# A change to a kernel

A Trainium2 kernel in Tile for eight cores. Each change is traced through the code before it is run; then its result is given, and at the end why.

## The inputs

From the reference program:

~~~python
D_MODEL = 1024
BATCH = 1
SEQ = 512
DEPTH = 2
N_MIXERS = 4
EXPAND = 2
D_INNER = EXPAND * D_MODEL
NORM_EPS = 1e-6
ROPE_THETA = 10000.0
Q_BLOCK = 128
A_HEADS = 16
A_HEAD_DIM = D_INNER // A_HEADS
A_IDX_HEADS = 16
A_IDX_DIM = 64
A_TOPK_MAX = 256
A_SPLITS = (A_HEADS * A_HEAD_DIM, A_HEAD_DIM, A_HEAD_DIM, A_IDX_HEADS * A_IDX_DIM, A_IDX_DIM, A_IDX_HEADS, D_INNER)
B_HEADS = 16
B_HEAD_DIM = D_INNER // B_HEADS
B_CONFIGS = ((128, 1), (512, 4), (2048, 16))
C_HEADS = 8
C_QK_DIM = D_MODEL // C_HEADS
C_V_DIM = D_INNER // C_HEADS
C_CHUNK = 128
C_SPLITS = (C_HEADS * C_QK_DIM, C_HEADS * C_QK_DIM, D_INNER, D_INNER)
D_HEADS = 16
D_K_DIM = D_INNER // D_HEADS
D_V_DIM = D_INNER // D_HEADS
D_CHUNK = 64
kernel_name = "hybrid_dsa_dilated_retnet_hgrn2_trunk"
_drawn_inputs = setup_float32
def setup_float32(seed: int = 0) -> dict:
    key = jax.random.key(0)
    ks = jax.random.split(key, 13)
    a_cols = sum(A_SPLITS)
    c_cols = sum(C_SPLITS)
    na, nb_, nc, nd = (_n_layers_of(m) for m in range(N_MIXERS))
    def w(k, shape, fan_in):
        return jax.random.normal(k, shape, jnp.float32) * (fan_in ** -0.5)
    return {
        "x": jax.random.normal(ks[0], (BATCH, SEQ, D_MODEL), jnp.float32),
        "norm_g": 1.0 + 0.02 * jax.random.normal(ks[1], (DEPTH, D_MODEL), jnp.float32),
        "final_g": 1.0 + 0.02 * jax.random.normal(ks[2], (D_MODEL,), jnp.float32),
        "a_w_in": w(ks[3], (na, D_MODEL, a_cols), D_MODEL),
        "a_w_out": w(ks[4], (na, D_INNER, D_MODEL), D_INNER),
        "b_w_in": w(ks[5], (nb_, D_MODEL, 4 * D_INNER), D_MODEL),
        "b_w_out": w(ks[6], (nb_, D_INNER, D_MODEL), D_INNER),
        "c_w_in": w(ks[7], (nc, D_MODEL, c_cols), D_MODEL),
        "c_w_out": w(ks[8], (nc, D_INNER, D_MODEL), D_INNER),
        "d_w_in": w(ks[9], (nd, D_MODEL, 4 * D_INNER), D_MODEL),
        "d_w_out": w(ks[10], (nd, D_INNER, D_MODEL), D_INNER),
        "hgrn_lb_logits": 0.5 * jax.random.normal(ks[11], (DEPTH, D_INNER), jnp.float32),
    }
def setup_float32(seed=0):
    import zlib
    import numpy as np
    out = dict(_drawn_inputs(seed))
    spreads = {}
    factors = {'norm_g': 4.63, 'final_g': 2.786}
    for name, (base, spread) in spreads.items():
        noise = np.random.default_rng([zlib.crc32(name.encode()), seed]).standard_normal(out[name].shape)
        drawn = base * np.exp(spread * noise) if base else spread * noise
        out[name] = __import__('jax').numpy.asarray(drawn.astype(out[name].dtype))
    for name, factor in factors.items():
        out[name] = (out[name] * factor).astype(out[name].dtype)
    return out
def setup_inputs():
    return {k: jnp.asarray(v).astype(jnp.bfloat16) for k, v in setup_float32(0).items()}
~~~

## The kernel

This version passes the check below. Parts that the changes do not touch are left out, as marked.

~~~python
import numpy as np
import ml_dtypes
import concourse.bass as bass
from concourse import mybir
from concourse.libnrt import ArmIdentity
from concourse.kernels.custom_comms.operand import get_peer_info
F32 = mybir.dt.float32
F16 = mybir.dt.float16
BF = mybir.dt.bfloat16
ALU = mybir.AluOpType
ACT = mybir.ActivationFunctionType
AX = mybir.AxisListType
G = [list(range(8))]
ET = mybir.EngineType
ENG = {ET.PE, ET.Activation, ET.DVE, ET.Pool}
NR = 5
WS = 1024.0
def input_shard_spec():
    return {}
def _tables():
    f = (10000.0 ** (-np.arange(0, 128, 2) / 128.0)).astype(np.float32)
    t = np.arange(512).astype(np.float32)
    ang = (t[:, None] * f[None, :]).astype(np.float32)
    c = np.cos(ang.astype(np.float64)).astype(np.float32)
    s = np.sin(ang.astype(np.float64)).astype(np.float32)
    ci, si = c[:, ::2] / WS, s[:, ::2] / WS
    own = np.zeros((8, 64, 244), np.float32)
    qrot = np.zeros((8, 128, 2, 64), np.float32)
# ... lines 29 to 79 left out
def kernel(tc, ins, outs):
    nc = tc.nc
    V, S, P, T, Q = nc.vector, nc.scalar, nc.gpsimd, nc.tensor, nc.sync
# ... lines 83 to 89 left out
    with tc.sbuf_pool(name="sb", bufs=1) as sb, tc.sbuf_pool(name="wk", bufs=2) as wk, \
            tc.psum_pool(name="ps", bufs=6) as ps, tc.psum_pool(name="pacc", bufs=2) as pacc:
        def bank(shape=(128, 512), dt=F32, name="p"):
            return ps.tile(list(shape), dt, tag="p", name=name)
        def abank(shape=(128, 512), dt=F32, name="o"):
            return pacc.tile(list(shape), dt, tag="o", name=name)
        share = {"fa0": "xin", "fa1": "xin1x", "wikf": "sz1x", "q1": "wq", "q2": "wz", "sz1": "zz", "th": "iqrot", "hgd0": "sqj", "hgd1": "wiqf",
                 "sz": "xT", "Sr": "iqd", "Sl": "xin", "hgF": "iqb", "h2s": "hs", "Sm": "iqa", "Sa": "iqb", "below": "iqb", "r1": "sz1x", "rz": "iqr", "fo": "xo",
                 "cs": "qd", "vT1": "qst", "v1": "zd", "htok": "wq", "h2": "zz", "zh": "iqa", "th1": "sz1x", "poz": "iqr", "qh10": "kall", "pTa": "xin1", "pTb": "wkv",
                 "m0": "wik", "m1": "wikh", "m2": "wikl", "xg": "xoh", "e00": "xoh", "e01": "iqh", "e10": "iql", "e11": "vall",
                 "qh00": "W2", "qh11": "kc", "oz10": "mb", "oz11": "cm",
                 "self_": "wiq", "qsw": "iqr", "iqp": "wiqh", "iqsw": "xin", "qr": "wiql", "oz": "wiq", "b1": "zst"}
        def st(shape, dt, name):
            return sb.tile(list(shape), dt, name=name, tag=share.get(name, name))
        def gate(tile_ap, dep_ap):
            P.tensor_copy(tile_ap, dep_ap)
        idb = st([128, 128], BF, "idb")
# ... lines 107 to 118 left out
        wq = st([128, 8, 256], BF, "wq")
        wz = st([128, 8, 256], BF, "wz")
        S.dma_start_transpose(out=gT[:].unsqueeze(1), in_=ins["norm_g"][:, :].rearrange("l (k p) -> (l k) p", p=128))
        pid = Q.partition_id()
        own_x = x.rearrange("(i c) d -> c i d", c=8)[bass.ds(pid, 1), :, :].rearrange("c i d -> (c i) d")
# ... lines 124 to 140 left out
        wrm = st([128, 512], F16, "wrm")
        def warm(n):
            pw = bank()
            for _ in range(n):
                T.matmul(pw[:], ones16[:], wrm[:], start=True, stop=True)
# ... lines 146 to 154 left out
        wiql = st([128, 8, 128], F16, "wiql")
        wiqf = st([128, 8, 128], F32, "wiqf")
        wikf = st([128, 8, 80], F32, "wikf")
        wikh = st([128, 8, 80], F16, "wikh")
        wikl = st([128, 8, 80], F16, "wikl")
        with tc.manual_schedule(engines=ENG | {ET.SP}):
            P.memset(ones16[:], 1.0)
            P.memset(wrm[:], 0.0)
            P.memset(mhalf[:], -0.5)
            P.memset(onesf[:], 1.0)
            P.memset(onesb[:], 1.0)
            warm(11)
            pxo = bank([128, 8, 64], BF)
            for k in range(8):
                T.transpose(pxo[:, k, :], xo[:, k * 128:(k + 1) * 128], idb[0:64, 0:64])
            warm(3)
            V.tensor_copy(gf[:].rearrange("p l k -> p (l k)"), gT[:])
            V.tensor_scalar(gs[:], gf[:, 0, :], WS, None, ALU.mult)
            hf = (slice(0, 4), slice(4, 8))
            for e in hf:
                for t in range(2):
                    V.tensor_tensor(wiqf[:, e, :].rearrange("p k (t h j) -> p k t h j", t=2, h=2)[:, :, t, :, :],
                                    wiq[:, e, :].rearrange("p k (h t j) -> p k t h j", h=2, t=2)[:, :, t, :, :],
                                    gs[:, e].unsqueeze(2).unsqueeze(3).to_broadcast([128, 4, 2, 32]), ALU.mult)
                S.copy(wiqh[:, e, :], wiqf[:, e, :])
            S.copy(xoT[:], pxo[:])
            S.activation(sq[:], xo[:], ACT.Square, accum_out=ssq[:])
            for e in hf:
                V.tensor_tensor(wiql[:, e, :], wiqf[:, e, :], wiqh[:, e, :], ALU.subtract)
            V.tensor_scalar(ms[:], ssq[:], 1.0 / 1024, 1e-6, ALU.mult, ALU.add)
            P.tensor_copy(idf[:], idb[0:64, 0:64])
            P.tensor_copy(id16[:], idb[:])
            P.tensor_tensor(rst[:], ms[:], mhalf[0:64, :], ALU.pow)
            V.tensor_tensor(wikf[:], wik[:], gs[:].unsqueeze(2).to_broadcast([128, 8, 80]), ALU.mult)
            V.tensor_copy(wikh[:], wikf[:])
            V.tensor_tensor(wikl[:], wikf[:], wikh[:], ALU.subtract)
            P.tensor_tensor(xoh[:], xoT[:], gf[:, 0, :].unsqueeze(2).to_broadcast([128, 8, 64]), ALU.mult)
            iall = st([128, 8, 2, 64], F16, "iall")
            kall = st([128, 8, 64], F16, "kall")
            vall = st([128, 4, 128], F16, "vall")
            iqd = st([128, 2, 8, 64], F16, "iqd")
            ex1 = tc.collective(replica_groups=G, shared_outs=[iall[:], kall[:], vall[:], iqd[:]], sems=4, stream="e1")
            cc = ex1.__enter__()
            ro = st([64, 192], F32, "ro")
            piq = abank()
            for e in hf:
                for j, w_ in enumerate((wiqh, wiql)):
                    for k in range(e.start, e.stop):
                        T.matmul(piq[:], w_[:, k, :], xT[:, k, :], start=(k == 0 and j == 0), stop=(k == 7 and j == 1))
            warm(4)
            pk2 = bank([64, 80])
            n = 0
            for k in range(8):
                for w_ in (wikh, wikl):
                    T.matmul(pk2[:], xoT[:, k, :], w_[:, k, :], start=(n == 0), stop=(n == 15))
                    n += 1
            kst = st([64, 3, 128], F16, "kst")
            P.memset(kst[:, 2, 64:128], 0.0)
            ta = st([128, 512], F32, "iqa")
            tb2 = st([128, 512], F32, "iqb")
            iqsw = st([128, 512], F32, "iqsw")
            c8 = lambda t: t[:].rearrange("p (c i) -> p c i", c=8)
            ci8 = lambda t: t.rearrange("p (i c) -> p c i", c=8)
            S.copy(c8(iqsw)[0:64, :, :], ci8(piq[64:128, :]))
            S.copy(c8(iqsw)[64:128, :, :], ci8(piq[0:64, :]))
            V.tensor_scalar(ro[:], own[:, 0:192], rst[:], None, ALU.mult)
            V.tensor_tensor(c8(ta), ci8(piq[:]), iqrot[:, 0, :].rearrange("p (c i) -> p c i", c=8), ALU.mult)
            P.tensor_tensor(tb2[:], iqsw[:], iqrot[:, 1, :], ALU.mult)
            iwr = st([64, 2, 16], F16, "iwr")
            S.mul(iwr[:, 0, :], pk2[:, 64:80], 1.0 / WS)
            def rope_tok(dst, src, cos, sin, d, nm):
                ta = st([64, 2 * d], F32, nm + "a")
                tb_ = st([64, 2 * d], F32, nm + "b")
                cb = cos.unsqueeze(1).to_broadcast([64, 2, d])
                V.tensor_tensor(ta[:].rearrange("p (t j) -> p t j", t=2), src.rearrange("p (t j) -> p t j", t=2), cb, ALU.mult)
                V.tensor_tensor(tb_[:, 0:d], src[:, d:2 * d], sin, ALU.mult)
                V.tensor_tensor(tb_[:, d:2 * d], src[:, 0:d], sin, ALU.mult)
                V.tensor_tensor(dst[:, 0:d], ta[:, 0:d], tb_[:, 0:d], ALU.subtract)
                V.tensor_tensor(dst[:, d:2 * d], ta[:, d:2 * d], tb_[:, d:2 * d], ALU.add)
            ikr = st([64, 64], F32, "ikr")
            rope_tok(ikr, pk2[:, 0:64], ro[:, 128:160], ro[:, 160:192], 32, "ri")
            V.tensor_copy(kst[:, 1, :].rearrange("p (a j) -> p a j", a=2), ikr[:].unsqueeze(1).to_broadcast([64, 2, 64]))
            V.scalar_tensor_tensor(iwr[:, 1, :], pk2[:, 64:80], 1.0 / WS, iwr[:, 0, :], ALU.mult, ALU.subtract)
            V.tensor_tensor(kst[:, 2, 0:64], ikr[:], kst[:, 1, 0:64], ALU.subtract)
            iqr = st([128, 8, 64], F32, "iqr")
            iqh = st([128, 8, 64], F16, "iqh")
            iql = st([128, 8, 64], F16, "iql")
            V.tensor_tensor(iqh[:], c8(ta), c8(tb2), ALU.add)
            iwm = st([128, 2, 4, 2, 8], F32, "iwm")
            iwp = st([128, 2, 4, 2], F32, "iwp")
            def spread():
                for l in range(2):
                    V.tensor_tensor(iwm[:, l, :, :, :], piw[:, :, 16 * l:16 * l + 16].rearrange("p b (r g) -> p b g r", g=2),
                                    misc[:, 768:776].unsqueeze(1).unsqueeze(1).to_broadcast([128, 4, 2, 8]), ALU.mult)
                V.tensor_reduce(iwp[:], iwm[:], AX.X, ALU.add)
            W2 = st([128, 8, 2, 64], F16, "W2")
            sTb = misc[:, 512:768].rearrange("p (b i) -> p b i", b=4).unsqueeze(2).to_broadcast([128, 4, 2, 64])
            def w2(e):
                P.tensor_tensor(W2[:, :, e, :].rearrange("p (b g) i -> p b g i", b=4), sTb, iwp[:, e, :, :].unsqueeze(3).to_broadcast([128, 4, 2, 64]), ALU.mult)
            warm(4)
            pit = bank([128, 2, 64], F16)
            for a in range(2):
                T.transpose(pit[:, a, :], kst[:, a + 1, :], id16[0:64, 0:64])
            piw = bank([128, 4, 32])
            for b in range(4):
                T.matmul(piw[:, b, :], misc[0:64, b * 128:(b + 1) * 128], iwr[:].rearrange("p l r -> p (l r)"), start=True, stop=True)
            prr = bank([128, 64])
            T.matmul(prr[:], rst[:].to_broadcast([64, 128]), idf[:], start=True, stop=True)
            iT = st([128, 2, 64], F16, "iT")
            S.copy(iT[:], pit[:])
            pk = bank([64, 256])
            for k in range(8):
                T.matmul(pk[:], xoh[:, k, :], wkv[:, k, :], start=(k == 0), stop=(k == 7))
            n0 = cc.remote_dma_broadcast_einops(iall[:], iT[:], remote_sem=cc.sems[3], repeat="R p a i -> S p R a i")
            rrow = st([128, 64], F32, "rrow")
            S.copy(rrow[:], prr[:])
            def do_iql():
                V.tensor_tensor(iqr[:], c8(ta), iqh[:], ALU.subtract)
                V.tensor_tensor(iql[:], iqr[:], c8(tb2), ALU.add)
            tot = 0
            for hl, src in ((0, iqh), (1, iql)):
                if hl:
                    do_iql()
                    spread()
                for t in range(2):
                    tot += cc.remote_dma_broadcast_einops(
                        iqd[hl * 64 + t * 32:hl * 64 + t * 32 + 32, :, :, :], src[t * 64:t * 64 + 64, :, :],
                        remote_sem=cc.sems[2], rearrange="R (h j) S i -> S j h R i", sizes=dict(h=2, j=32))
            gate(wq[0:1, 0, 0:1], iql[0:1, 0, 0:1])
            gate(wz[0:1, 0, 0:1], iql[0:1, 0, 0:1])
            gate(cm[0:1, 0:1], iql[0:1, 0, 0:1])
            Q.dma_start(out=wq[:], in_=aw[:, :, bass.ds(pid * 256, 256)])
            Q.dma_start(out=wz[:], in_=aw[:, :, bass.ds(pid * 256 + 3408, 256)])
            Q.dma_start(out=cm[:], in_=tb["cm"][bass.ds(pid, 1), :, :].rearrange("c i d -> (c i) d"))
            w2(0)
            w2(1)
            cc.wait_inc(cc.sems[3], n0, acquire=[iall[:]])
            cc.wait_inc(cc.sems[2], tot, acquire=[iqd[:]])
            qst = st([128, 2, 8, 64], F16, "qst")
            zst = st([128, 2, 8, 64], F16, "zst")
            qd = st([128, 2, 8, 64], F16, "qd")
            qsw = st([128, 2, 8, 64], F16, "qsw")
            zd = st([128, 8, 2, 64], F16, "zd")
            def proj(w_, dst, h, late=False):
                pq = bank([128, 512])
                for k in range(8):
                    T.matmul(pq[:], wg[:, w_, k, h * 128:(h + 1) * 128], xT[:, k, :], start=(k == 0), stop=(k == 7))
                ev = lambda: S.copy(dst[:, h, :, :], ci8(pq[:]))
                if late:
                    return ev
                ev()
            def a2a(dst, recv, nm):
                with tc.collective(replica_groups=G, shared_outs=[recv[:]], sems=1, stream=nm) as cc:
                    n1 = cc.remote_dma_broadcast_einops(recv[:], dst[:], remote_sem=cc.sems[0], rearrange="R p h S i -> S p R h i")
                    cc.wait_inc(cc.sems[0], n1, acquire=[recv[:]])
            warm(5)
            mb = st([128, 512], BF, "mb")
            P.memset(mb[64:128, :], 0.0)
            def kslot(tile, a, nb, lo=0, hi=128):
                return tile[lo:hi, :, a, :].rearrange("p r (k i) -> p k r i", k=4)[:, 0:nb, :, :]
            iqp = st([128, 2, 4, 8, 16], F16, "iqp")
            for g in range(2):
                V.tensor_copy(iqp[:, g, :, :, :], iqd[:, g, :, :].rearrange("p r (b i) -> p b r i", b=4))
            rope_tok(kst[:, 0, :], pk[:, 0:128], ro[:, 0:64], ro[:, 64:128], 64, "rk")
            vst = st([64, 128], F16, "vst")
            V.tensor_scalar(vst[:], pk[:, 128:256], rst[:], 0.5, ALU.mult, ALU.mult)
            qrs = st([128, 2, 64], F32, "qrs")
            V.scalar_tensor_tensor(qrs[:], qrot[:], 128.0 ** -0.5, rrow[:].unsqueeze(1).to_broadcast([128, 2, 64]), ALU.mult, ALU.mult)
            wo0 = [sb.tile([128, 4, 1024], BF, name="wo0", tag="wo%d" % j) for j in range(4)]
            wl1 = st([128, 8, 4, 256], BF, "wl1")
            rot1 = st([128, 2, 512], F16, "rot1")
            b1 = st([128, 512], F16, "b1")
            gF = st([128, 512], BF, "gF")
            wos = [(j, e) for j in range(4) for e in range(2)]
            def load_wo0(js):
                for j, e in js:
                    Q.dma_start(out=wo0[j][:, e * 2:e * 2 + 2, :], in_=awo[:, j * 4 + e * 2:j * 4 + e * 2 + 2, :])
            xg = st([128, 8, 64], F16, "xg")
            P.tensor_tensor(xg[:], xoT[:], gf[:, 1, :].unsqueeze(2).to_broadcast([128, 8, 64]), ALU.mult)
            idF = st([128, 128], F32, "idF")
            P.tensor_copy(idF[:], idb[:])
            selb = st([128, 4, 2, 128], BF, "selb")
            qr = st([128, 4, 8, 2, 16], F16, "qr")
            selb = st([128, 4, 2, 128], BF, "selb")
            for g in range(2):
                P.tensor_copy(selb[:, :, g, :], misc[:, 0:512].rearrange("p (b q) -> p b q", b=4))
            kc = st([128, 4, 128], F16, "kc")
            def kv_path():
                pkt = bank([128, 64], F16)
                T.transpose(pkt[:], kst[:, 0, :], id16[0:64, 0:64])
                kT = st([128, 64], F16, "kT")
                S.copy(kT[:], pkt[:])
                n1 = cc.remote_dma_broadcast_einops(kall[:], kT[:], remote_sem=cc.sems[0], repeat="R p i -> S p R i")
                n2 = cc.remote_dma_broadcast_einops(vall[:], vst[:], remote_sem=cc.sems[1], repeat="R (k i) f -> S (R i) k f", sizes=dict(k=4, i=16))
                P.tensor_tensor(wg[:, 0, 4:8, :], wq[:, 4:8, :], gf[:, 0, 4:8].unsqueeze(2).to_broadcast([128, 4, 256]), ALU.mult)
                gate(wo0[0][0:1, 0, 0:1], wz[0:1, 0, 0:1])
                load_wo0(wos[:3])
                for k in range(2, 8, 2):
                    P.tensor_tensor(wg[:, 1, k:k + 2, :], wz[:, k:k + 2, :], gf[:, 0, k:k + 2].unsqueeze(2).to_broadcast([128, 2, 256]), ALU.mult)
                cc.wait_inc(cc.sems[0], n1, acquire=[kall[:]])
                cc.wait_inc(cc.sems[1], n2, acquire=[vall[:]])
                ex1.__exit__(None, None, None)
                P.tensor_copy(kc[:].rearrange("p k (r i) -> p k r i", r=8), kall[:].rearrange("p r (k i) -> p k r i", k=4))
            def wq_(ks):
                for k in ks:
                    S.activation(wg[:, 0, k, :], wq[:, k, :], ACT.Copy, scale=gf[:, 0, k:k + 1])
            pscf = abank([128, 512])
            psc = pscf[0:64, :]
            tiles = [(b, g) for b in (3, 2, 1, 0) for g in range(2)]
            rel = {}
            def score(b, g):
                N = 128 * (b + 1)
                pr = bank([128, 512])
                T.matmul(pr[:, 0:N], iqp[:, g, b, :, :], kslot(iall, 0, b + 1), start=True, stop=False)
                T.matmul(pr[:, 0:N], iqp[:, g, b, :, :], kslot(iall, 1, b + 1), start=False, stop=True)
                rh = wk.tile([128, 512], F16, tag="rh", name="rh", bufs=4)
                S.activation(rh[:, 0:N], pr[:, 0:N], ACT.Relu)
                rl = wk.tile([128, 512], F16, tag="rl", name="rl", bufs=4)
                V.scalar_tensor_tensor(rl[:, 0:N], pr[:, 0:N], 0.0, rh[:, 0:N], ALU.max, ALU.subtract)
                rel[(b, g)] = (rh, rl)
            def ssum(n, b, g):
                N = 128 * (b + 1)
                rh, rl = rel[(b, g)]
                for e, r_ in enumerate((rh, rl)):
                    T.matmul(pscf[:, 0:N], W2[:, 2 * b + g, :, :], r_[:, 0:N], start=(n == 0 and e == 0), stop=(n == 7 and e == 1))
            for n in range(11):
                if n < 8:
                    score(*tiles[n])
                    if n == 1:
                        kv_path()
                    if 3 <= n < 7:
                        wq_((n - 3,))
                if n >= 3:
                    ssum(n - 3, *tiles[n - 3])
            Sl = st([64, 512], F32, "Sl")
            S.copy(Sl[:, 128:512], pscf[64:128, 128:512])
            S.copy(Sl[:, 0:128], pscf[64:128, 0:128])
            late = {}
            for k in range(2):
                S.activation(wg[:, 1, k, :], wz[:, k, :], ACT.Copy, scale=gf[:, 0, k:k + 1])
            proj(0, qst, 0)
            late[0] = proj(0, qst, 1, True)
            late[1] = proj(1, zst, 0, True)
            late[2] = proj(1, zst, 1, True)
            warm(16)
            lo = st([64, 1], F32, "lo")
            Sr = st([64, 512], F32, "Sr")
            V.tensor_tensor_reduce(Sr[:], psc, Sl[:], 1.0, 3e38, ALU.add, ALU.min, lo[:])
            Sa = st([64, 512], F32, "Sa")
            hi = st([64, 1], F32, "hi")
            V.tensor_tensor_reduce(Sa[:], Sr[:], cm[:], 1.0, -3e38, ALU.add, ALU.max, hi[:])
            V.tensor_scalar(hi[:], hi[:], lo[:], 1e-30, ALU.subtract, ALU.max)
            inv = st([64, 1], F32, "inv")
            V.reciprocal(inv[:], hi[:])
            nb = st([64, 1], F32, "nb")
            V.tensor_scalar(nb[:], lo[:], inv[:], -1.0, ALU.mult, ALU.mult)
            Sn = st([64, 512], F16, "Sn")
            S.activation(Sn[:], Sa[:], ACT.Relu, scale=inv[:], bias=nb[:])
            Sm = st([64, 512], F32, "Sm")
            q1 = st([128, 2, 8, 64], F32, "q1")
            q2 = st([128, 2, 8, 64], F32, "q2")
            exq = tc.collective(replica_groups=G, shared_outs=[qd[:], qsw[:]], sems=2, stream="e2q")
            ccq = exq.__enter__()
            def sendq(h):
                pat = "R p S i -> S p R i"
                n = ccq.remote_dma_broadcast_einops(qd[:, h, :, :], qst[:, h, :, :], remote_sem=ccq.sems[h], rearrange=pat)
                for c in (0, 64):
                    n += ccq.remote_dma_broadcast_einops(qsw[c:c + 64, h, :, :], qst[64 - c:128 - c, h, :, :], remote_sem=ccq.sems[h], rearrange=pat)
                return n
            def gotq(h, n):
                ccq.wait_inc(ccq.sems[h], n, acquire=[qd[:, h, :, :], qsw[:, h, :, :]])
            def qro(h, a):
                if a < 2:
                    P.tensor_tensor((q1, q2)[a][:, h, :, :], (qd, qsw)[a][:, h, :, :], qrs[:, a, :].unsqueeze(1).to_broadcast([128, 8, 64]), ALU.mult)
                else:
                    P.tensor_tensor(qr[:, :, :, h, :], q1[:, h, :, :].rearrange("p r (b i) -> p b r i", b=4),
                                    q2[:, h, :, :].rearrange("p r (b i) -> p b r i", b=4), ALU.subtract)
            cnt = st([64, NR + 1, 3], F32, "cnt")
            lev = st([64, NR], F32, "lev")
            thrs = st([64, NR + 1, 3], F32, "thrs")
            td = st([64, NR, 3], F32, "td")
            j3 = st([64, 3], F32, "j3")
            junk = [st([64, 512], F16, "junk%d" % e) for e in range(2)]
            junk2 = st([64, 512], F16, "junk2")
            for r in range(NR):
                t_ = own[:, 241:244] if r == 0 else thrs[:, r, :]
                S.activation(junk2[:], Sn[:], ACT.Sign, bias=t_[:, 2:3], scale=-1.0, accum_out=cnt[:, r, 2:3])
                if r in (0, 2, 3):
                    late[max(r - 1, 0)]()
                if r == 0:
                    nlo = st([64, 1], F32, "nlo")
                    P.tensor_scalar(nlo[:], lo[:], -1.0, None, ALU.mult)
                if r == 4:
                    S.activation(Sm[:], Sa[:], ACT.Identity, bias=nlo[:])
                if r == 0:
                    nq = sendq(0)
                    gotq(0, nq)
                    qro(0, 0)
                    nq = sendq(1)
                    qro(0, 1)
                    qro(0, 2)
                    gotq(1, nq)
                    exq.__exit__(None, None, None)
                if r == 3:
                    qro(1, 0)
                    exz = tc.collective(replica_groups=G, shared_outs=[zd[:]], sems=1, stream="e2z")
                    ccz = exz.__enter__()
                    nz = ccz.remote_dma_broadcast_einops(zd[:], zst[:], remote_sem=ccz.sems[0], rearrange="R p h S i -> S p R h i")
                    gate(wo0[1][0:1, 2, 0:1], zst[0:1, 0, 0, 0:1])
                    qro(1, 1)
                    qro(1, 2)
                    ccz.wait_inc(ccz.sems[0], nz, acquire=[zd[:]])
                    exz.__exit__(None, None, None)
                V.tensor_scalar(junk[0][:], Sn[:], t_[:, 0:1], 0.0, ALU.is_lt, ALU.add, accum_out=cnt[:, r, 0:1])
                if r:
                    V.tensor_tensor(td[:, r, :], t_, own[:, 211 + 3 * r:214 + 3 * r], ALU.add)
                V.tensor_scalar(junk[1][:], Sn[:], t_[:, 1:2], 0.0, ALU.is_lt, ALU.add, accum_out=cnt[:, r, 1:2])
                V.scalar_tensor_tensor(j3[:], cnt[:, r, :], 1.0, own[:, 208:211], ALU.mult, ALU.is_le, accum_out=lev[:, r:r + 1])
                V.scalar_tensor_tensor(thrs[:, r + 1, :], own[:, 226 + 3 * r:229 + 3 * r], lev[:, r:r + 1], td[:, r, :] if r else own[:, 211:214], ALU.mult, ALU.add)
            load_wo0(wos[3:])
            for k in range(0, 8, 2):
                for e in range(2):
                    Q.dma_start(out=wl1[:, k + e, :, :], in_=bw[:, k + e, :, bass.ds(pid * 256, 256)])
            Q.dma_start(out=rot1[:], in_=tb["rot1"][:, :, :])
            Q.dma_start(out=b1[:], in_=tb["b1"][:, :])
            for e in range(2):
                Q.dma_start(out=gF[64 * e:64 * e + 64, :], in_=ins["final_g"][512 * e:512 * e + 512].unsqueeze(0).to_broadcast([64, 512]))
            zz = st([128, 16, 64], F32, "zz")
            P.tensor_tensor(zz[:], zd[:].rearrange("p r h i -> p (r h) i"), rrow[:].unsqueeze(1).to_broadcast([128, 16, 64]), ALU.mult)
            up = st([64, 1], F32, "up")
            V.tensor_scalar(up[:], thrs[:, NR, 0:1], 3.0 * 4.0 ** -(NR + 1), None, ALU.add)
            S.activation(junk2[:], Sn[:], ACT.Sign, bias=up[:], scale=-1.0, accum_out=cnt[:, NR, 0:1])
            below = st([64, 512], F32, "below")
            V.scalar_tensor_tensor(below[:], Sn[:], up[:], Sm[:], ALU.is_lt, ALU.mult)
            m8 = st([64, 8], F32, "m8")
            V.max(m8[:], below[:])
            rk = st([64, 1], F32, "rk")
            V.tensor_scalar(rk[:], cnt[:, NR, 0:1], 272.0, 258.0, ALU.min, ALU.max)
            thr = st([64, 1], F32, "thr")
            j8 = st([64, 8], F32, "j8")
            V.scalar_tensor_tensor(j8[:], own[:, 192:200], rk[:], m8[:], ALU.is_equal, ALU.mult, accum_out=thr[:])
            V.tensor_scalar(mb[0:64, :], Sm[:], thr[:], -1e30, ALU.is_lt, ALU.mult)
            th = st([128, 16, 64], F32, "th")
            sz = st([128, 16, 64], F32, "sz")
            def silu():
                S.activation(th[:], zz[:], ACT.Tanh, scale=0.5)
                for sl in (slice(32, 64), slice(0, 32)):
                    P.tensor_tensor(sz[:, :, sl], zz[:, :, sl], th[:, :, sl], ALU.mult)
                    P.tensor_tensor(sz[:, :, sl], sz[:, :, sl], zz[:, :, sl], ALU.add)
            oz = st([128, 16, 64], F16, "oz")
            pSs, pms, dns, dgs, pes, po0 = {}, {}, {}, {}, {}, {}
            def rows0(b):
                N = 128 * (b + 1)
                for g in range(2):
                    pS = bank([128, 512])
                    T.matmul(pS[:, 0:N], qr[:, b, 4 * g:4 * g + 4, :, :], kc[:, 0:b + 1, :], start=True, stop=False)
                    T.matmul(pS[:, 0:N], selb[:, b, g, :], mb[:, 0:N], start=False, stop=True)
                    pSs[(b, g)] = pS
            def soft0(b, mid=None):
                N = 128 * (b + 1)
                pms[b] = wk.tile([128, 2, 512], F16, tag="pm", name="pm", bufs=3)
                dns[b] = wk.tile([128, 2], F32, tag="dn", name="dn", bufs=4)
                for g in range(2):
                    mx = wk.tile([128, 1], F32, tag="mx0", name="mx0", bufs=8)
                    V.tensor_reduce(mx[:], pSs[(b, g)][:, 0:N], AX.X, ALU.max, negate=True)
                    S.activation(pms[b][:, g, 0:N], pSs[(b, g)][:, 0:N], ACT.Exp, bias=mx[:], accum_out=dns[b][:, g:g + 1])
                if mid:
                    mid()
            def diag0(b):
                rd = wk.tile([128, 2], F32, tag="rd", name="rd", bufs=2)
                V.reciprocal(rd[:], dns[b][:])
                dgs[b] = wk.tile([128, 2, 128], F16, tag="dgr", name="dgr", bufs=2)
                for g in range(2):
                    V.tensor_scalar(dgs[b][:, g, :], id16[:], rd[:, g:g + 1], None, ALU.mult)
            lates = []
            def late0():
                while lates:
                    lates.pop(0)()
            def tr0(b, engs, evs="SV"):
                pe = wk.tile([128, 4, 256], F16, tag="pe", name="pe", bufs=3)
                for n, k0 in enumerate(range(0, b + 1, 2)):
                    nk = min(2, b + 1 - k0)
                    pt = bank([128, 2, 256])
                    for k in range(k0, k0 + nk):
                        for g in range(2):
                            T.matmul(pt[:, k - k0, g * 128:(g + 1) * 128], pms[b][:, g, k * 128:(k + 1) * 128], dgs[b][:, g, :], start=True, stop=True)
                    eng = S.copy if engs[n] == "S" else V.tensor_copy
                    def ev(eng=eng, o=pe[:, k0:k0 + nk, :], i=pt[:, 0:nk, :]):
                        eng(o, i)
                    if engs[n] in evs:
                        ev()
                    else:
                        lates.append(ev)
                pes[b] = pe
            def pv0(b):
                j = b // 2
                if b % 2:
                    po0[j] = abank([128, 2, 256])
                for k in range(b + 1):
                    T.matmul(po0[j][:, b % 2, :], vall[:, k, :], pes[b][:, k, :], start=(k == 0), stop=(k == b))
            def v4(ap):
                return ap.rearrange("p b (h i) -> p b h i", i=16)
            def fin0(j):
                V.tensor_tensor(oz[:, :, 32 * j:32 * j + 32].rearrange("p h (b i) -> p b h i", b=2), v4(po0[j][:]), sz[:, :, 32 * j:32 * j + 32].rearrange("p h (b i) -> p b h i", b=2), ALU.mult)
            for b in (3, 2, 1, 0):
                rows0(b)
            soft0(3)
            silu()
            soft0(2)
            diag0(3)
            soft0(1, mid=lambda: tr0(3, "SV", evs="S"))
            soft0(0)
            diag0(2)
            late0()
            tr0(2, "SV", evs="S")
            diag0(1)
            late0()
            pv0(3)
            tr0(1, "S")
            diag0(0)
            pv0(2)
            fin0(1)
            tr0(0, "S")
            pv0(1)
            pv0(0)
            fin0(0)
            warm(3)
            hT = st([128, 8, 64], F32, "hT")
            hg = [st([128, 2, 64], F16, "hg%d" % p) for p in range(4)]
            hs = st([128, 8, 64], BF, "hs")
            hgd = [st([128, 2, 8, 2, 64], F16, "hgd%d" % a) for a in range(2)]
            r1 = st([128, 8, 64], F16, "r1")
            ex3 = tc.collective(replica_groups=G, shared_outs=[hgd[0][:], hgd[1][:], r1[:]], sems=5, stream="e3")
            cc = ex3.__enter__()
            for p in range(4):
                py = bank([128, 2, 64])
                two = slice(2 * p, 2 * p + 2)
                for k in range(2):
                    d = p * 2 + k
                    for h in range(16):
                        T.matmul(py[:, k, :], wo0[h // 4][:, h % 4, d * 128:(d + 1) * 128], oz[:, h, :], start=(h == 0), stop=(h == 15))
                for k in range(2):
                    d = p * 2 + k
                    V.scalar_tensor_tensor(hg[p][:, k, :], py[:, k, :], gf[:, 1, d:d + 1], xg[:, d, :], ALU.mult, ALU.add)
                V.tensor_tensor(hT[:, two, :], py[:], xoT[:, two, :], ALU.add)
                S.activation(hs[:, two, :], hT[:, two, :], ACT.Square)
                n1 = cc.remote_dma_broadcast_einops(hgd[p // 2][:, p % 2, :, :, :], hg[p][:], remote_sem=cc.sems[p], repeat="R p k i -> S p R k i")
            def hm(k):
                return hgd[k // 4][:, (k // 2) % 2, :, k % 2, :].rearrange("p r (k i) -> p k r i", k=4)
            pqk = {(g, 0): bank() for g in range(2)}
            def r1x(ks, h, g):
                for k in ks:
                    T.matmul(pqk[(g, h)][:], wl1[:, k, g, h * 128:(h + 1) * 128], hm(k), start=(k == 0), stop=(k == 7))
            def got(p):
                cc.wait_inc(cc.sems[p], n1, acquire=[hgd[p // 2][:, p % 2, :, :, :]])
            got(0)
            for g in range(2):
                r1x((0, 1), 0, g)
            pss = bank([64, 1])
            for k in range(8):
                T.matmul(pss[:], hs[:, k, :], onesb[:, 0:1], start=(k == 0), stop=(k == 7))
            m_ = st([64, 1], F32, "n1m")
            V.tensor_scalar(m_[:], pss[:], 1.0 / 1024, 1e-6, ALU.mult, ALU.add)
            r_ = st([64, 1], F32, "n1r")
            P.tensor_tensor(r_[:], m_[:], mhalf[0:64, :], ALU.pow)
            got(1)
            for g in range(2):
                r1x((2, 3), 0, g)
            pr_ = bank([128, 64])
            T.matmul(pr_[:], r_[:].to_broadcast([64, 128]), idf[:], start=True, stop=True)
            r1o = st([128, 64], F16, "n1rr")
            V.tensor_copy(r1o[:], pr_[:])
            n2 = cc.remote_dma_broadcast_einops(r1[:], r1o[:], remote_sem=cc.sems[4], repeat="R p i -> S p R i")
            for p in (2, 3):
                got(p)
                for g in range(2):
                    r1x((2 * p, 2 * p + 1), 0, g)
            cc.wait_inc(cc.sems[4], n2, acquire=[r1[:]])
            ex3.__exit__(None, None, None)
            wo1 = [sb.tile([128, 4, 1024], BF, name="wo1", tag="wo%d" % j) for j in range(4)]
            gate(wo1[0][0:1, 0, 0:1], r1[0:1, 0, 0:1])
            for j in range(4):
                for e in range(2):
                    Q.dma_start(out=wo1[j][:, e * 2:e * 2 + 2, :], in_=bwo[:, j * 4 + e * 2:j * 4 + e * 2 + 2, :])
            r1k = r1[:].rearrange("p r (k i) -> p k r i", k=4)
            cs = st([128, 2, 512], F16, "cs")
            for a in range(2):
                V.tensor_tensor(cs[:, a, :].rearrange("p (k r i) -> p k r i", k=4, r=8), rot1[:, a, :].rearrange("p (k r i) -> p k r i", k=4, r=8), r1k, ALU.mult)
            rz16 = st([128, 512], F16, "rz16")
            P.tensor_copy(rz16[:].rearrange("p (k r i) -> p k r i", k=4, r=8), r1k)
            qkh = {}
            def rope1(g, h, W=V):
                m = [st([128, 512], F16, "m%d" % (2 * g + j)) for j in range(2)]
                o_ = st([128, 512], F16, "qh%d%d" % (g, h))
                e = es[(g, h)]
                W.tensor_tensor(m[0][:], e[:], cs[:, 0, :], ALU.mult)
                W.tensor_tensor(m[1][:], e[:], cs[:, 1, :], ALU.mult)
                V.tensor_tensor(o_[0:64, :], m[0][0:64, :], m[1][64:128, :], ALU.subtract)
                V.tensor_tensor(o_[64:128, :], m[0][64:128, :], m[1][0:64, :], ALU.add)
                qkh[(g, h)] = o_
            es = {}
            def evac(g, h):
                e = st([128, 512], F16, "e%d%d" % (g, h))
                S.activation(e[:], pqk[(g, h)][:], ACT.Copy, scale=(-128.0 ** -0.5 if g == 0 else 1.0))
                es[(g, h)] = e
# ... lines 660 to 671 left out
            def rows1(h):
                for b in (3, 2, 1, 0):
                    N = 128 * (b + 1)
                    if b:
                        pS = bank([128, 512])
                    o = 0 if b else 256
                    T.matmul(pS[:, o:o + N], qkh[(0, h)][:, b * 128:(b + 1) * 128], qkh[(1, h)][:, 0:N], start=True, stop=True)
                    pS1[(h, b)] = pS[:, o:o + N]
            def soft1(h, bs):
                if h not in dn1:
                    dn1[h] = wk.tile([128, 4], F32, tag="dn1", name="dn1")
                for b in bs:
                    N = 128 * (b + 1)
                    mx = wk.tile([128, 1], F32, tag="mx", name="mx", bufs=8)
                    jk = wk.tile([128, 512], F32, tag="pm", name="jk", bufs=3)
                    V.tensor_tensor_reduce(jk[:, 0:N], pS1[(h, b)], b1[:, (3 - b) * 128:512], 1.0, 3e38, ALU.add, ALU.min, mx[:])
                    pm1[(h, b)] = wk.tile([128, 512], F16, tag=("rh", "rl")[b % 2], name="pm1", bufs=4)
                    S.activation(pm1[(h, b)][:, 0:N], jk[:, 0:N], ACT.Exp, scale=-1.0, bias=mx[:], accum_out=dn1[h][:, b:b + 1])
            def diag1(h, bs):
                lo_, n = min(bs), len(bs)
                rd = wk.tile([128, 4], F32, tag="rd1", name="rd1", bufs=4)
                V.reciprocal(rd[:, 0:n], dn1[h][:, lo_:lo_ + n])
                for b in bs:
                    dg1[(h, b)] = wk.tile([128, 128], F16, tag="dgr1", name="dgr1", bufs=8)
                    V.tensor_scalar(dg1[(h, b)][:], id16[:], rd[:, b - lo_:b - lo_ + 1], None, ALU.mult)
            pt1 = {}
            def trm(h):
                for b in (3, 2, 1, 0):
                    if b:
                        pt = bank([128, 4, 128])
                    o = 0 if b else 2
                    pt1[(h, b)] = pt[:, o:o + b + 1, :]
                    for k in range(b + 1):
                        T.matmul(pt[:, o + k, :], pm1[(h, b)][:, k * 128:(k + 1) * 128], dg1[(h, b)][:], start=True, stop=True)
            def tre(h, eng):
                for b in (3, 2, 1, 0):
                    (S.copy if eng[3 - b] == "S" else V.tensor_copy)(pT1[h][:, 0:b + 1, b * 128:(b + 1) * 128], pt1[(h, b)])
            pvs = {}
            def vproj(h, ks):
                if h not in pvs:
                    pvs[h] = abank([128, 512])
                for k in ks:
                    T.matmul(pvs[h][:], wl1[:, k, 2, h * 128:(h + 1) * 128], hm(k), start=(k == 0), stop=(k == 7))
                if ks[-1] == 7:
                    V.tensor_tensor(vT1[:, h, :], pvs[h][:], rz16[:], ALU.mult)
            def vtr(h):
                pv = bank([128, 4, 128], F16)
                for k2 in range(4):
                    T.transpose(pv[:, k2, :], vT1[:, h, k2 * 128:(k2 + 1) * 128], id16[:])
                S.mul(v1[:, :, h * 128:h * 128 + 128], pv[:], 0.5)
            zp = {}
            def zmm(h):
                zp[h] = bank([128, 512])
                for k in range(8):
                    T.matmul(zp[h][:], wl1[:, k, 3, h * 128:(h + 1) * 128], hm(k), start=(k == 0), stop=(k == 7))
            def zsilu(h):
                z1 = wk.tile([128, 512], F32, tag="pe", name="z1", bufs=3)
                V.tensor_tensor(z1[:], zp[h][:], rz16[:], ALU.mult)
                t1 = wk.tile([128, 512], F32, tag="t1", name="t1")
                S.activation(t1[:], z1[:], ACT.Tanh, scale=0.5)
                P.tensor_tensor(t1[:], t1[:], z1[:], ALU.mult)
                P.tensor_tensor(sz1[:, h, :], t1[:], z1[:], ALU.add)
# ... lines 734 to 737 left out
            def zhalf(a):
                pz = bank([128, 256])
                pzh.append(pz)
                for k in range(8):
                    T.matmul(pz[:], wl1[:, k, 3, 128:256], hm(k)[:, 2 * a:2 * a + 2, :, :], start=(k == 0), stop=(k == 7))
            def zf1(a):
                sl = slice(a * 256, a * 256 + 256)
                V.tensor_tensor(zh[:, sl], pzh[a][:], rz16[:, sl], ALU.mult)
                S.activation(th1[:, sl], zh[:, sl], ACT.Tanh, scale=0.5)
            def zf2(a):
                sl = slice(a * 256, a * 256 + 256)
                if a == 0:
                    V.tensor_tensor(oz1[1][:, :, 0:32].rearrange("p c (k i) -> p k c i", k=2), po1[1][:, sl].rearrange("p (k c i) -> p k c i", k=2, c=8),
                                    poz[:, sl].rearrange("p (k c i) -> p k c i", k=2, c=8), ALU.mult)
                    return
                V.tensor_tensor(poz[:, sl], po1[1][:, sl], zh[:, sl], ALU.mult)
                for k in range(2 * a, 2 * a + 2):
                    sk = slice(k * 128, k * 128 + 128)
                    V.scalar_tensor_tensor(oz1[1][:, :, 16 * k:16 * k + 16], th1[:, sk].rearrange("p (c i) -> p c i", c=8),
                                           1.0, poz[:, sk].rearrange("p (c i) -> p c i", c=8), ALU.add, ALU.mult)
            def send1(h):
                return cc4.remote_dma_broadcast_einops(od[h][:], oz1[h][:], remote_sem=cc4.sems[h], rearrange="R p S i -> S p R i")
            def pv1(h, bs):
                if h not in po1:
                    po1[h] = abank()
                for b in bs:
                    for k in range(b + 1):
                        T.matmul(po1[h][:, b * 128:(b + 1) * 128], v1[:, k, h * 128:(h + 1) * 128], pT1[h][:, k, b * 128:(b + 1) * 128], start=(k == 0), stop=(k == b))
            def fin1(h):
                V.tensor_tensor(oz1[h][:].rearrange("p c (k i) -> p k c i", k=4), po1[h][:].rearrange("p (k c i) -> p k c i", k=4, c=8),
                                sz1[:, h, :].rearrange("p (k c i) -> p k c i", k=4, c=8), ALU.mult)
                return send1(h)
# ... lines 770 to 773 left out
            def wout1(h, a):
                py = bank([128, 2, 2, 64])
                for k in range(2):
                    for e in range(2):
                        d = e * 4 + 2 * a + k
                        for r in range(8):
                            T.matmul(py[:, k, e, :], wo1[r // 2][:, 2 * (r % 2) + h, d * 128:(d + 1) * 128], od[h][:, r, :], start=(r == 0), stop=(r == 7))
                V.tensor_tensor((hv if h == 0 else h2)[:, 2 * a:2 * a + 2, :, :], py[:], hv[:, 2 * a:2 * a + 2, :, :], ALU.add)
# ... lines 782 to 829 left out
            def trn(a):
                for k in range(2 * a, 2 * a + 2):
                    T.transpose(pth[a][:, (k - 2 * a) * 128:(k - 2 * a + 1) * 128], h2[:, k, :, :].rearrange("p h i -> p (h i)"), idF[:])
            def ssum(a):
                for k in range(2 * a, 2 * a + 2):
                    for e in range(2):
                        for o in range(2):
                            T.matmul(ps2[64 * o:64 * o + 64, :], h2s[:, k, e, :], onesb[:, 0:1], start=(k == 0 and e == 0), stop=(k == 3 and e == 1))
            def sq2(a):
                S.activation(h2s[:, 2 * a:2 * a + 2, :, :], h2[:, 2 * a:2 * a + 2, :, :], ACT.Square)
            def gmul(a):
                V.tensor_tensor(hgF[:, a * 256:a * 256 + 256], pth[a][:], gF[:, a * 256:a * 256 + 256], ALU.mult)
# ... lines 842 to 881 left out
~~~

## The check

Each version is built for the chip and then run in the instruction-level simulator with its race detector on. The run must end, and the outputs must be finite and agree with the reference within bounds. A version can fail by a data race, a semaphore race, a deadlock, NaN or inf, wrong values, a read of memory that it has not written, or a refusal by the build. The simulator fills memory that was never written with NaN and refuses most reads of bytes that still belong to an earlier tile. Tile gives a tile its slot at its first write; tiles of one tag take their slots in the order in which the code first writes them, while other ready work may be reordered; a deadlock over slots is found when the kernel is built. The race detector takes semaphore waits and drains, with what follows from them, as order. Queue order serves between TensorE's matmuls and transposes, except in the row-tile case below; on another engine it does not order a compute instruction's write after an earlier compute instruction's read, whatever the distance. It also counts as data races, when nothing orders them, two engines on one PSUM bank and 32-partition quadrant, reads included; two matmuls from different row tiles of one tiling mode into one bank and quadrant; and two Pool instructions in which different Q7 cores both read or both write the same 16 partitions, the cores being counted from each operand's start partition. A wait on an engine's compute instruction covers its earlier compute instructions. Most reads of SBUF or PSUM bytes last written under another tensor's name are refused, padding included.

## Change 1, to the kernel above

~~~diff
--- before.py
+++ after.py
@@ -233,9 +233,6 @@
                 V.tensor_tensor(dst[:, d:2 * d], ta[:, d:2 * d], tb_[:, d:2 * d], ALU.add)
             ikr = st([64, 64], F32, "ikr")
             rope_tok(ikr, pk2[:, 0:64], ro[:, 128:160], ro[:, 160:192], 32, "ri")
-            V.tensor_copy(kst[:, 1, :].rearrange("p (a j) -> p a j", a=2), ikr[:].unsqueeze(1).to_broadcast([64, 2, 64]))
-            V.scalar_tensor_tensor(iwr[:, 1, :], pk2[:, 64:80], 1.0 / WS, iwr[:, 0, :], ALU.mult, ALU.subtract)
-            V.tensor_tensor(kst[:, 2, 0:64], ikr[:], kst[:, 1, 0:64], ALU.subtract)
             iqr = st([128, 8, 64], F32, "iqr")
             iqh = st([128, 8, 64], F16, "iqh")
             iql = st([128, 8, 64], F16, "iql")
@@ -268,6 +265,9 @@
             n0 = cc.remote_dma_broadcast_einops(iall[:], iT[:], remote_sem=cc.sems[3], repeat="R p a i -> S p R a i")
             rrow = st([128, 64], F32, "rrow")
             S.copy(rrow[:], prr[:])
+            V.tensor_copy(kst[:, 1, :].rearrange("p (a j) -> p a j", a=2), ikr[:].unsqueeze(1).to_broadcast([64, 2, 64]))
+            V.scalar_tensor_tensor(iwr[:, 1, :], pk2[:, 64:80], 1.0 / WS, iwr[:, 0, :], ALU.mult, ALU.subtract)
+            V.tensor_tensor(kst[:, 2, 0:64], ikr[:], kst[:, 1, 0:64], ALU.subtract)
             def do_iql():
                 V.tensor_tensor(iqr[:], c8(ta), iqh[:], ALU.subtract)
                 V.tensor_tensor(iql[:], iqr[:], c8(tb2), ALU.add)
@@ -346,9 +346,9 @@
                 S.copy(kT[:], pkt[:])
                 n1 = cc.remote_dma_broadcast_einops(kall[:], kT[:], remote_sem=cc.sems[0], repeat="R p i -> S p R i")
                 n2 = cc.remote_dma_broadcast_einops(vall[:], vst[:], remote_sem=cc.sems[1], repeat="R (k i) f -> S (R i) k f", sizes=dict(k=4, i=16))
+                gate(wo0[0][0:1, 0, 0:1], wz[0:1, 0, 0:1])
+                load_wo0(wos[:2])
                 P.tensor_tensor(wg[:, 0, 4:8, :], wq[:, 4:8, :], gf[:, 0, 4:8].unsqueeze(2).to_broadcast([128, 4, 256]), ALU.mult)
-                gate(wo0[0][0:1, 0, 0:1], wz[0:1, 0, 0:1])
-                load_wo0(wos[:3])
                 for k in range(2, 8, 2):
                     P.tensor_tensor(wg[:, 1, k:k + 2, :], wz[:, k:k + 2, :], gf[:, 0, k:k + 2].unsqueeze(2).to_broadcast([128, 2, 256]), ALU.mult)
                 cc.wait_inc(cc.sems[0], n1, acquire=[kall[:]])
@@ -396,7 +396,7 @@
             late[0] = proj(0, qst, 1, True)
             late[1] = proj(1, zst, 0, True)
             late[2] = proj(1, zst, 1, True)
-            warm(16)
+            warm(20)
             lo = st([64, 1], F32, "lo")
             Sr = st([64, 512], F32, "Sr")
             V.tensor_tensor_reduce(Sr[:], psc, Sl[:], 1.0, 3e38, ALU.add, ALU.min, lo[:])
@@ -451,6 +451,8 @@
                     gotq(0, nq)
                     qro(0, 0)
                     nq = sendq(1)
+                    gate(wo0[1][0:1, 0, 0:1], qst[0:1, 1, 0, 0:1])
+                    load_wo0(wos[2:4])
                     qro(0, 1)
                     qro(0, 2)
                     gotq(1, nq)
@@ -460,7 +462,7 @@
                     exz = tc.collective(replica_groups=G, shared_outs=[zd[:]], sems=1, stream="e2z")
                     ccz = exz.__enter__()
                     nz = ccz.remote_dma_broadcast_einops(zd[:], zst[:], remote_sem=ccz.sems[0], rearrange="R p h S i -> S p R h i")
-                    gate(wo0[1][0:1, 2, 0:1], zst[0:1, 0, 0, 0:1])
+                    gate(wo0[2][0:1, 0, 0:1], zst[0:1, 0, 0, 0:1])
                     qro(1, 1)
                     qro(1, 2)
                     ccz.wait_inc(ccz.sems[0], nz, acquire=[zd[:]])
@@ -471,7 +473,7 @@
                 V.tensor_scalar(junk[1][:], Sn[:], t_[:, 1:2], 0.0, ALU.is_lt, ALU.add, accum_out=cnt[:, r, 1:2])
                 V.scalar_tensor_tensor(j3[:], cnt[:, r, :], 1.0, own[:, 208:211], ALU.mult, ALU.is_le, accum_out=lev[:, r:r + 1])
                 V.scalar_tensor_tensor(thrs[:, r + 1, :], own[:, 226 + 3 * r:229 + 3 * r], lev[:, r:r + 1], td[:, r, :] if r else own[:, 211:214], ALU.mult, ALU.add)
-            load_wo0(wos[3:])
+            load_wo0(wos[4:])
             for k in range(0, 8, 2):
                 for e in range(2):
                     Q.dma_start(out=wl1[:, k + e, :, :], in_=bw[:, k + e, :, bass.ds(pid * 256, 256)])
@@ -556,10 +558,10 @@
                 return ap.rearrange("p b (h i) -> p b h i", i=16)
             def fin0(j):
                 V.tensor_tensor(oz[:, :, 32 * j:32 * j + 32].rearrange("p h (b i) -> p b h i", b=2), v4(po0[j][:]), sz[:, :, 32 * j:32 * j + 32].rearrange("p h (b i) -> p b h i", b=2), ALU.mult)
+            silu()
             for b in (3, 2, 1, 0):
                 rows0(b)
             soft0(3)
-            silu()
             soft0(2)
             diag0(3)
             soft0(1, mid=lambda: tr0(3, "SV", evs="S"))
~~~

### Trace

1. The hunks, in order.
 - Hunk 1 removes three V writes after `rope_tok(ikr, ...)`: `kst[:, 1, :]`, `iwr[:, 1, :]` and `kst[:, 2, 0:64]`.
 - Hunk 2 puts the same three lines after `S.copy(rrow[:], prr[:])`.
 - Hunk 3 (`kv_path`) moves the `wo0[0]` gate before the P multiply and loads `wos[:2]` instead of `wos[:3]`.
 - Hunk 4 makes `warm(16)` into `warm(20)`, on a "p" bank.
 - Hunk 5 adds a gate on `wo0[1]` and `load_wo0(wos[2:4])` at r == 0.
 - Hunk 6 gates `wo0[2]` in place of `wo0[1]` at r == 3.
 - Hunk 7 loads `wos[4:]`.
 - Hunk 8 moves `silu()` before the `rows0` loop.

2. Hunks 1 and 2: who reads those bytes between the old place and the new one? Three readers stand there.
 - `T.transpose(pit[:, a, :], kst[:, a + 1, :], id16[0:64, 0:64])`: a = 0 reads `kst[:, 1, :]`, 64 partitions by 128 columns; a = 1 reads `kst[:, 2, :]`.
 - `T.matmul(piw[:, b, :], misc[0:64, ...], iwr[:].rearrange("p l r -> p (l r)"), ...)` for b = 0..3 reads all 32 columns of `iwr`, row l = 1 included.
 - `S.copy(iT[:], pit[:])`, and then the broadcast of `iT` into `iall`, consume the transposes.

3. Does another printed line fill those bytes earlier? `kst = st([64, 3, 128], F16, "kst")` is followed by `P.memset(kst[:, 2, 64:128], 0.0)`, which covers only the last 64 columns of row 2. `rope_tok(kst[:, 0, :], ...)` comes much later and covers row 0. `iwr[:, 0, :]` is written by `S.mul(iwr[:, 0, :], pk2[:, 64:80], 1.0 / WS)`; row 1 has no other writer. So at a = 0 all of `kst[:, 1, :]` is without a writer, at a = 1 columns 0 to 63 of row 2 are, and so are columns 16 to 31 of the flattened `iwr`.

4. Could the scheduler place the moved V lines before the transposes? The block is under `tc.manual_schedule(engines=ENG | {ET.SP})`, and dependencies follow the code's order. A read traced first and a write traced later make a write-after-read edge, so V waits for T. That edge holds the late write behind the early read and cannot supply its data.

5. What do the bytes hold? The share table names neither `kst` nor `iwr` as a key or as a value, so each has its own tag and, in the printed lines, no earlier tenant. The memory is as the simulator fills it: NaN, never written. The first such access is the a = 0 transpose of `kst[:, 1, :]`. Left to run on, NaN would pass through `pit` and `iT` to `iall` on every core and into every score. The finding is a read of memory that was never written, on every schedule.

6. Hunks 3, 5, 6, 7: is each half of `wo0` loaded exactly once? `wos` is (0,0),(0,1),(1,0),(1,1),(2,0),...,(3,1). `wos[:2]` loads tile 0, `wos[2:4]` tile 1, `wos[4:]` tiles 2 and 3: eight loads. The P gate on `wo0[1][0:1, 0, 0:1]` is overwritten by the following DMA of that half, and the gate on `wo0[2][0:1, 0, 0:1]` by the (2,0) load; Tile orders these overlapping writes. The new gate's source `qst[0:1, 1, 0, 0:1]` is written by `late[0]`, called by `late[max(r - 1, 0)]()` at r = 0, which stands above it. Both gate operands are SBUF, which Pool may touch. Coverage is complete.

7. Hunk 4: four more matmuls into the same `pw` tile, each with `start=True`, from `ones16` and `wrm`, both memset. Nothing reads `pw`, and TensorE serves them in issue order.

8. Hunk 8: `silu()` reads `zz`, written by P above, and first-writes `th` (tag "iqrot") and `sz` (tag "xT"). The last printed `xT` readers are the late projections, at r = 0, 2 and 3; `iqrot` was read by the early V and P multiplies. Both lie above. `rows0` reads `qr`, `kc`, `selb` and `mb`, none written by `silu`, and its "p" bank sequence is unchanged. No slot cycle appears.

9. Weighing: hunks 3 to 8 show nothing wrong. Hunks 1 and 2 put three writes behind their only readers, and the write-after-read edge preserves that wrong order. The first fault to be met should be the transpose of unwritten `kst[:, 1, :]`, then the matmul on unwritten `iwr[:, 1, :]`. The symptom may be reported as NaN, but its cause is the unwritten read. The forecast is a failure by reading memory never written.

Verdict before the run: it reads memory that it has not written, or goes out of bounds (chance of passing: 2 in 100).

### Result

The version read memory that it had not written, or went out of bounds.

~~~text
concourse.bass_interp.WorkerFailure: Worker process crashed during simulation: 1 (exit code 1), 2 (exit code 1), 3 (exit code 1), 4 (exit code 1), 5 (exit code 1), 6 (exit code 1), 7 (exit code 1), 8 (exit code 1)
Worker 1 raised RuntimeError: Attempt to read data for sbuf tensor iwr_265 (id: 51) accessed memory that's partially uninitialized
(The other workers' errors are in this exception's `raised`, and on stderr.)
~~~

## Trying a fix

Steps 2 and 3 of the trace found this fault: `iwr_265` (id 51), which Worker 1's message calls partially uninitialized, is `iwr`, whose row 1 the `piw` matmuls read. The three moved V writes belong directly before `pit`, after `iqh`, which also serves `kst`.

~~~diff
--- before.py
+++ after.py
@@ -250,4 +250,7 @@
                 P.tensor_tensor(W2[:, :, e, :].rearrange("p (b g) i -> p b g i", b=4), sTb, iwp[:, e, :, :].unsqueeze(3).to_broadcast([128, 4, 2, 64]), ALU.mult)
             warm(4)
+            V.tensor_copy(kst[:, 1, :].rearrange("p (a j) -> p a j", a=2), ikr[:].unsqueeze(1).to_broadcast([64, 2, 64]))
+            V.scalar_tensor_tensor(iwr[:, 1, :], pk2[:, 64:80], 1.0 / WS, iwr[:, 0, :], ALU.mult, ALU.subtract)
+            V.tensor_tensor(kst[:, 2, 0:64], ikr[:], kst[:, 1, 0:64], ALU.subtract)
             pit = bank([128, 2, 64], F16)
             for a in range(2):
@@ -266,7 +269,4 @@
             rrow = st([128, 64], F32, "rrow")
             S.copy(rrow[:], prr[:])
-            V.tensor_copy(kst[:, 1, :].rearrange("p (a j) -> p a j", a=2), ikr[:].unsqueeze(1).to_broadcast([64, 2, 64]))
-            V.scalar_tensor_tensor(iwr[:, 1, :], pk2[:, 64:80], 1.0 / WS, iwr[:, 0, :], ALU.mult, ALU.subtract)
-            V.tensor_tensor(kst[:, 2, 0:64], ikr[:], kst[:, 1, 0:64], ALU.subtract)
             def do_iql():
                 V.tensor_tensor(iqr[:], c8(ta), iqh[:], ALU.subtract)
~~~

Both `kst` rows and row 1 of `iwr` are now written before the transposes and the `piw` matmuls, so Tile makes TensorE wait for V. The writes still come after `iqh`, which needs nothing from them, so no cycle arises. The other hunks keep eight `wo0` loads and the same order of bank tiles. The remaining risk is a fault in the early loads or the moved `silu()` that the first stop hid. Chance of passing: 88 in 100.

The patched version passed the check.

The run confirms that writing the three results before `pit` and `piw` closes the fault, in the simulator only, since the patched version was not run on a chip. It is a cure: every byte that the three lines write is now written before its first reader. Given up is the place after `rrow`; the writes still follow `iqh`. Their old place before `iqh` also stands ahead of both readers; it was not run together with the other hunks. The other hunks passed together, and none was tested alone.

## Why change 1 failed

The rule, from the code and the check: Tile orders accesses as traced, so a later write waits for the earlier read and cannot feed it. Before the change the three V lines stood right after `rope_tok(ikr, ...)`, ahead of both readers.

A chip would be harmed too (not run): `iT`, `iall` and the weights built from `piw` would be taken partly from bytes that the kernel had not yet written there.

The trace in hindsight. The forecast was right. Step 3 decided it: for `iwr`, "row 1 has no other writer", and its one writer was moved behind its reader.

False steps:
- Step 2, "Three readers stand there": two statements read those bytes, the transposes and the `piw` matmuls; `S.copy(iT[:], pit[:])` reads `pit`.
- Step 8, "The last printed `xT` readers are the late projections, at r = 0, 2 and 3": those calls only run `S.copy(dst[:, h, :, :], ci8(pq[:]))`; the `xT` matmuls run inside `proj`, before `warm(20)`.
- Step 9, "their only readers": the moved subtract also reads `kst[:, 1, 0:64]`.
- Step 9, "The first fault to be met should be the transpose": the message shown names `iwr`. The printed text does not show why it was reported ahead of `kst`.

Hunks 3 to 8 also stand in the patched version, which settles them together and in the simulator only.

To carry over. When a block of writes is moved later in a Tile kernel, list every reader between the old and new places, column by column. A write traced after its reader waits for it instead of supplying it.
